# A change to a kernel

A Trainium2 kernel in Tile for eight cores. Each change is traced through the code before it is run; then its result is given, and at the end why.

## The inputs

From the reference program:

~~~python
D_MODEL = 2048
BATCH = 1
SEQ = 512
DEPTH = 1
GRID_W = 64
R_HEADS = 16
R_HEAD_DIM = 64
R_WIDTH = R_HEADS * R_HEAD_DIM
DECAY_LORA = 64
ICLR_LORA = 64
A_Q_HEADS = 16
A_KV_HEADS = 4
A_HEAD_DIM = 64
A_GROUP = A_Q_HEADS // A_KV_HEADS
A_WIDTH = A_Q_HEADS * A_HEAD_DIM
A_KV_WIDTH = A_KV_HEADS * A_HEAD_DIM
AXIS_DIM = A_HEAD_DIM // 2
Q_BLOCK = 128
ROPE_THETA = 10000.0
N_BRANCHES = 2
NORM_EPS = 1e-6
GN_EPS = 64e-5
SHIFT_SIZES = (R_WIDTH, R_WIDTH, R_WIDTH, 2 * DECAY_LORA, 2 * ICLR_LORA)
SHIFT_WIDTH = 3 * R_WIDTH + 2 * DECAY_LORA + 2 * ICLR_LORA
REST_SIZES = (R_WIDTH, A_WIDTH, A_KV_WIDTH, A_KV_WIDTH, A_WIDTH, N_BRANCHES * D_MODEL)
D_IN = SHIFT_WIDTH + 2 * R_WIDTH // 2 * 1 + 2 * A_WIDTH + 2 * A_KV_WIDTH + N_BRANCHES * D_MODEL - R_WIDTH + R_WIDTH // 1 * 0
kernel_name = "hybrid_rwkv7_axial_gqa_gated_block"
_first_inputs = setup_float32
_narrow_inputs = setup_float32
~~~

The reference program's inputs, by name, type and shape, before any split over the cores:

~~~text
x: bfloat16 [1, 512, 2048]
norm_g: bfloat16 [1, 2048]
w_in: bfloat16 [1, 2048, 11008]
shift_mu: bfloat16 [1, 2, 3328]
w0: bfloat16 [1, 2, 1024]
w_up: bfloat16 [1, 2, 64, 1024]
a0: bfloat16 [1, 2, 1024]
a_up: bfloat16 [1, 2, 64, 1024]
k_k: bfloat16 [1, 1024]
k_a: bfloat16 [1, 1024]
r_k: bfloat16 [1, 1024]
gn_w: bfloat16 [1, 1024]
gn_b: bfloat16 [1, 1024]
q_norm_g: bfloat16 [1, 64]
k_norm_g: bfloat16 [1, 64]
w_branch_rwkv: bfloat16 [1, 1024, 2048]
w_branch_attn: bfloat16 [1, 1024, 2048]
w_out: bfloat16 [1, 2048, 2048]
final_norm_g: bfloat16 [2048]
~~~

## The kernel

This version passes the check below.

~~~python
from contextlib import ExitStack, nullcontext
import numpy as np
import ml_dtypes
import concourse.bass as bass
import concourse.tile as tile
from concourse import mybir
from concourse.libnrt import PhysicalAddress
from concourse.masks import make_identity
from concourse.kernels.custom_comms.operand import get_peer_info
from concourse.replica_groups import logical_to_physical_core_id
BF = mybir.dt.bfloat16
F32 = mybir.dt.float32
ACT = mybir.ActivationFunctionType
ALU = mybir.AluOpType
AX = mybir.AxisListType
ALL = ("core_a", "core_b", "hbm")
GROUPS = [list(range(8))]
T, D, KT = 512, 2048, 16
NC4 = 12
KDEC = float(np.exp(-0.5))
def input_shard_spec():
    return {
        "w0": (None, None, ALL),
        "w_up": (None, None, None, ALL),
        "a0": (None, None, ALL),
        "a_up": (None, None, None, ALL),
        "k_k": (None, ALL),
        "k_a": (None, ALL),
        "r_k": (None, ALL),
        "gn_w": (None, ALL),
        "gn_b": (None, ALL),
        "w_branch_rwkv": (None, None, ALL),
        "w_branch_attn": (None, None, ALL),
        "w_out": (None, None, ALL),
        "final_norm_g": (ALL,),
    }
def _constants():
    p = np.arange(128)
    ident = np.eye(128)
    blockones = (p[:, None] // 64 == p[None, :] // 64).astype(np.float64)
    center = ident - blockones / 64.0
    perm = np.zeros((128, 128))
    for i in range(64):
        perm[2 * i + 1, 2 * i] = -1.0
        perm[2 * i, 2 * i + 1] = 1.0
    low = (p[:, None] < 64).astype(np.float64)
    dup = low * (p[:, None] == p[None, :] % 64)
    dperm = np.concatenate([perm[:, 0:64], perm[:, 0:64]], axis=1) * low
    ones64 = low * np.ones((128, 128))
    q = p % 64
    f = np.arange(64)
    masks = []
    for d in range(2):
        before = (q[:, None] < f[None, :]) if d == 0 else (q[:, None] > f[None, :])
        upto = before | (q[:, None] == f[None, :])
        after = (q[:, None] > f[None, :]) if d == 0 else (q[:, None] < f[None, :])
        masks += [-1.0 * before, 1.0 * upto, -1.0 * after]
    eye = (q[:, None] == f[None, :]).astype(np.float64)
    cb = np.concatenate([ident, blockones, center, perm, dup, dperm, ones64] + masks + [eye], axis=1)
    t = np.arange(T)
    freqs = 10000.0 ** (-np.arange(0, 32, 2, dtype=np.float64) / 32.0)
    ang = np.concatenate([(t // 64)[:, None] * freqs, (t % 64)[:, None] * freqs], axis=1)
    pair = q // 2
    cs = np.concatenate([np.cos(ang)[:, pair].T, np.sin(ang)[:, pair].T], axis=1)
    fl = np.ones((8, 66))
    fl[0, 64] = fl[7, 65] = 0.0
    return cb.astype(ml_dtypes.bfloat16), cs.astype(np.float32), fl.astype(np.float32)
def kernel(tc, ins, outs):
    nc = tc.nc
    V, A, G, PE, SP = nc.vector, nc.scalar, nc.gpsimd, nc.tensor, nc.sync
    x, w_in, out = ins["x"], ins["w_in"], outs[0]
    pid = nc.partition_id()
    cb_np, cs_np, fl_np = _constants()
    cb_d = nc.inline_tensor(cb_np, name="cbt")
    cs_d = nc.inline_tensor(cs_np, name="cst")
    fl_d = nc.inline_tensor(fl_np, name="flt")
    stack = ExitStack()
    with stack:
        sb = stack.enter_context(tc.sbuf_pool(name="sb", bufs=1))
        mmp = stack.enter_context(tc.psum_pool(name="mm", bufs=2))
        axp = stack.enter_context(tc.psum_pool(name="aux", bufs=3))
        atp = stack.enter_context(tc.psum_pool(name="atp", bufs=2))
        ptp = stack.enter_context(tc.psum_pool(name="ptp", bufs=1))
        def S(shape, name, dt=BF, tag=None, bufs=None):
            if tag is None:
                return sb.tile(shape, dt, name=name)
            return sb.tile(shape, dt, name=name, tag=tag, bufs=bufs)
        def aux(shape, dt=F32):
            return axp.tile(shape, dt, name="aux", tag="aux")
        def mmt():
            return mmp.tile([128, T], F32, name="mm", tag="mm")
        def att(shape, dt=F32):
            return atp.tile(shape, dt, name="att", tag="att")
        xw = S([66, D], "xw", tag="c4", bufs=NC4)
        flag = S([66, 1], "flag", F32)
        prow_g = S([16, 128], "prow_g")
        prow = S([10, 128], "prow")
        prow2 = S([11, 128], "prow2")
        mu = ins["shift_mu"]
        ident0 = S([128, 128], "ident0")
        make_identity(nc, ident0[:])
        ET = mybir.EngineType
        phase1 = ExitStack()
        phase1.enter_context(tc.manual_schedule(engines={ET.SP, ET.PE, ET.Activation, ET.DVE}))
        def after(bi, other):
            tc.add_manual_dep(bi.ins, getattr(other, "ins", other).name, mybir.DependencyInfo(
                mybir.DependencyClass.Sync, mybir.DependencyReason.DATA), reason="dma order")
        A.preload_act_table_set("natural_log_exp_and_others")
        junk = S([128, 1024], "junk", tag="f2", bufs=8)
        junk2 = S([128, 1024], "junk2", tag="f2", bufs=8)
        gate = [None]
        def loadw(name, parts, eng=SP):
            n = sum(c for _, c in parts)
            t = S([128, KT, n], name, tag="c4", bufs=NC4)
            o = 0
            for col, c in parts:
                bi = eng.dma_start(out=t[:, :, o:o + c],
                                   in_=w_in[0, :, bass.ds(col, c)].rearrange("(k p) c -> p k c", p=128))
                if gate[0] is not None:
                    after(bi, gate[0])
                o += c
            return t
        def load2(name, rows, nk=KT, eng=SP):
            ts = []
            for i in range(nk // 8):
                t = S([128, 8, 256], f"{name}{i}", tag="c4", bufs=NC4)
                bi = eng.dma_start(out=t[:], in_=rows[i * 1024:(i + 1) * 1024].rearrange("(k p) c -> p k c", p=128))
                if gate[0] is not None:
                    after(bi, gate[0])
                ts.append(t)
            return ts
        w_lora = load2("w_lora", w_in[0, 0:1024, 3072:3328], 8)
        SP.dma_start(out=xw[0:64, :], in_=x[0, bass.ds(pid * 64, 64), :])
        SP.dma_start(out=prow_g[:], in_=ins["norm_g"][0, :].rearrange("(a p) -> a p", p=128))
        SP.dma_start(out=flag[:], in_=fl_d[bass.ds(pid, 1), :].rearrange("o p -> p o"))
        A.dma_start(out=xw[64:65, :], in_=x[0, bass.ds((pid * 64 + (T - 1)) % T, 1), :])
        A.dma_start(out=xw[65:66, :], in_=x[0, bass.ds((pid * 64 + 64) % T, 1), :])
        for i in range(2):
            m3 = mu[0, i, 0:3072].rearrange("(j r c) -> j r c", j=3, r=8)
            A.dma_start(out=prow[3 * i:3 * i + 3, :], in_=m3[:, bass.ds(pid, 1), :].rearrange("j r c -> j (r c)"))
            A.dma_start(out=prow[6 + 2 * i:8 + 2 * i, :], in_=mu[0, i, 3072:3328].rearrange("(j c) -> j c", j=2))
        w_lora += load2("w_lorb", w_in[0, 1024:2048, 3072:3328], 8)
        w_k = loadw("w_k", [(pid * 128 + 1024, 128)])
        upw = S([128, 2, 128], "upw")
        G.dma_start(out=prow2[0:2, :], in_=ins["w0"][0])
        G.dma_start(out=prow2[2:4, :], in_=ins["a0"][0])
        for i, nm in enumerate(["k_k", "k_a", "r_k", "gn_w", "gn_b"]):
            G.dma_start(out=prow2[4 + i:5 + i, :], in_=ins[nm][0:1, :])
        for j, nm in enumerate(["q_norm_g", "k_norm_g"]):
            G.dma_start(out=prow2[9 + j:10 + j, :].rearrange("o (e c) -> o e c", e=2),
                        in_=ins[nm][0:1, :].unsqueeze(1).to_broadcast([1, 2, 64]))
        G.dma_start(out=upw[:, 0, :], in_=ins["w_up"][0].rearrange("d r c -> (d r) c"))
        G.dma_start(out=upw[:, 1, :], in_=ins["a_up"][0].rearrange("d r c -> (d r) c"))
        epsx = S([128, 1], "epsx", F32)
        V.memset(epsx[:], 1e-6)
        epsgn = S([128, 1], "epsgn", F32)
        V.memset(epsgn[:], 64e-5)
        ln220 = S([128, 1], "ln220", F32)
        V.memset(ln220[:], float(10.0 * np.log(2.0)))
        gT = S([128, 16], "gT", F32)
        pg = aux([128, 16], BF)
        PE.transpose(pg[:], prow_g[:], ident0[0:16, 0:16])
        V.tensor_copy(gT[:], pg[:])
        ssx = S([66, 2], "ssx", F32)
        rsx = S([66, 1], "rsx", F32)
        dg = S([66, 66], "dg")
        A.activation(junk[0:66, :], xw[:, 0:1024], ACT.Square, accum_out=ssx[:, 0:1])
        V.scalar_tensor_tensor(junk2[0:66, :], xw[:, 1024:2048], 1.0, xw[:, 1024:2048], ALU.mult, ALU.mult, accum_out=ssx[:, 1:2])
        V.tensor_tensor(rsx[:], ssx[:, 0:1], ssx[:, 1:2], ALU.add)
        A.activation(rsx[:], rsx[:], ACT.Ln, scale=1.0 / D, bias=epsx[0:66, :])
        A.activation(rsx[:], rsx[:], ACT.Exp, scale=-0.5)
        V.tensor_scalar(dg[:], ident0[0:66, 0:66], rsx[:], flag[:], ALU.mult, ALU.mult)
        hown = S([128, KT, 64], "hown", tag="f2", bufs=8)
        hedge = S([128, KT, 2], "hedge")
        for g in range(4):
            pt = aux([128, 4, 66])
            for k4 in range(4):
                k = g * 4 + k4
                PE.matmul(pt[:, k4, :], xw[:, k * 128:(k + 1) * 128], dg[:], start=True, stop=True)
            gs = slice(g * 4, g * 4 + 4)
            if g < 3:
                V.tensor_tensor(hown[:, gs, :], pt[:, :, 0:64], gT[:, gs].unsqueeze(2).to_broadcast([128, 4, 64]), ALU.mult)
            else:
                for k4 in range(4):
                    A.activation(hown[:, g * 4 + k4, :], pt[:, k4, 0:64], ACT.Copy, scale=gT[:, g * 4 + k4:g * 4 + k4 + 1])
            V.tensor_tensor(hedge[:, gs, :], pt[:, :, 64:66], gT[:, gs].unsqueeze(2).to_broadcast([128, 4, 2]), ALU.mult)
        NQ = 4
        hq = [S([128, 8, KT // NQ, 64], f"hq{i}") for i in range(NQ)]
        lall = S([128, 8, 128], "lall")
        oa_all = S([128, 8, T], "oa_all")
        or_all = [S([128, 8, 256], f"or_all{i}") for i in range(2)]
        PAT = "R p f -> S p R f"
        cc1 = phase1.enter_context(tc.collective(replica_groups=GROUPS, shared_outs=[t[:] for t in hq + [lall, oa_all] + or_all], sems=NQ + 4))
        for q in range(NQ):
            kq = KT // NQ
            cc1.remote_dma_broadcast_einops(hq[q][:].rearrange("p r k t -> p r (k t)"),
                                            hown[:, q * kq:(q + 1) * kq, :].rearrange("p k t -> p (k t)"),
                                            remote_sem=cc1.sems[q], repeat=PAT)
            cc1.wait_inc(cc1.sems[q], 16, acquire=[hq[q][:]])
        gate[0] = cc1.last_trigger
        w_r = loadw("w_r", [(pid * 128, 128)])
        def proj(ps, w, r0=0, nr=8, c0_=0, cn=128, run=1):
            for k in range(KT):
                wk = w[k // 8][:, k % 8, c0_:c0_ + cn] if isinstance(w, list) else w[:, k, c0_:c0_ + cn]
                with tc.high_priority() if k % run else nullcontext():
                    PE.matmul(ps.rearrange("p (r t) -> p r t", t=64), wk, hq[k // kq][:, r0:r0 + nr, k % kq, :],
                              start=(k == 0), stop=(k == KT - 1))
        ps_l = aux([128, 2, 66])
        for j in range(2):
            for k in range(KT):
                wk = w_lora[k // 8][:, k % 8, 128 * j:128 * j + 128]
                PE.matmul(ps_l[:, j, 1:65], wk, hown[:, k, :], start=(k == 0), stop=(k == KT - 1))
            for k in range(KT):
                wk = w_lora[k // 8][:, k % 8, 128 * j:128 * j + 128]
                PE.matmul(ps_l[:, j, 0:66:65], wk, hedge[:, k, :], start=(k == 0), stop=(k == KT - 1))
        A.preload_act_table_set("exp_and_others")
        par = S([128, 21], "par", F32)
        pp = att([128, 10], BF)
        PE.transpose(pp[:], prow[:], ident0[0:10, 0:10])
        V.tensor_copy(par[:, 0:10], pp[:])
        def pc(i):
            return par[:, i:i + 1]
        c0 = S([128, 5], "c0", F32)
        V.tensor_tensor(c0[:, 3:5], par[:, 6:8], par[:, 8:10], ALU.add)
        V.tensor_scalar(c0[:, 3:5], c0[:, 3:5], -1.0, 1.0, ALU.mult, ALU.add)
        lsh = S([128, 2, 64], "lsh", F32)
        lown = S([128, 2, 64], "lown")
        for j in range(2):
            A.activation(lsh[:, j, :], ps_l[:, j, 1:65], ACT.Copy, scale=c0[:, 3 + j:4 + j])
        for j in range(2):
            V.scalar_tensor_tensor(lsh[:, j, :], ps_l[:, j, 0:64], pc(6 + j), lsh[:, j, :], ALU.mult, ALU.add)
            dst = lsh if j == 0 else lown
            V.scalar_tensor_tensor(dst[:, j, :], ps_l[:, j, 2:66], pc(8 + j), lsh[:, j, :], ALU.mult, ALU.add)
        A.activation(lown[:, 0, :], lsh[:, 0, :], ACT.Tanh)
        V.tensor_tensor(c0[:, 0:3], par[:, 0:3], par[:, 3:6], ALU.add)
        V.tensor_scalar(c0[:, 0:3], c0[:, 0:3], -1.0, 1.0, ALU.mult, ALU.add)
        cc1.remote_dma_broadcast_einops(lall[:], lown[:].rearrange("p j t -> p (j t)"), remote_sem=cc1.sems[NQ], repeat=PAT)
        cc1.wait_inc(cc1.sems[NQ], 16, acquire=[lall[:]])
        gate[0] = cc1.last_trigger
        cb = S([128, cb_np.shape[1]], "cb")
        SP.dma_start(out=cb[:], in_=cb_d[:, :])
        ident, blockones, center, perm = (cb[:, i * 128:(i + 1) * 128] for i in range(4))
        dup, dperm, ones64 = (cb[0:64, i * 128:(i + 1) * 128] for i in range(4, 7))
        m0 = 7 * 128
        maskT = [cb[:, m0 + 192 * d: m0 + 192 * d + 128] for d in range(2)]
        maskN = [cb[:, m0 + 192 * d + 128: m0 + 192 * d + 192] for d in range(2)]
        eye = cb[:, m0 + 384: m0 + 448]
        w_v = loadw("w_v", [(pid * 128 + 2048, 128)])
        smk = S([128, T + 64], "smk")
        G.memset(smk[:], 1.0)
        G.memset(smk[:].rearrange("p (n t) -> p n t", t=64)[:, :, 0:1], 0.0)
        smask = [smk[:, 0:T], smk[:, 1:T + 1]]
        sh = [S([128, T], f"sh{j}", F32, tag="f2", bufs=8) for j in range(3)]
        shb = [S([128, T], f"shb{j}") for j in range(3)]
        rb, kb, vb = shb
        v3 = lambda t: t[:].rearrange("p (n t) -> p n t", t=64)
        def shift(j, ps):
            A.activation(sh[j][:], ps[:], ACT.Copy, scale=c0[:, j:j + 1])
            V.scalar_tensor_tensor(sh[j][:, 1:T], ps[:, 0:T - 1], pc(j), sh[j][:, 1:T], ALU.mult, ALU.add)
            V.scalar_tensor_tensor(shb[j][:, 0:T - 1], ps[:, 1:T], pc(3 + j), sh[j][:, 0:T - 1], ALU.mult, ALU.add)
            V.tensor_copy(shb[j][:, T - 1:T], sh[j][:, T - 1:T])
        lws, thas, cums, E1, e2s, ar, bt, kt_, keff = [], [], [], [], [], [], [], [], []
        ps_k = mmt()
        proj(ps_k[:], w_k)
        pp2 = att([128, 12], BF)
        PE.transpose(pp2[:, 0:11], prow2[:], ident0[0:11, 0:11])
        V.tensor_copy(par[:, 10:21], pp2[:, 0:11])
        half = S([128, 6], "half", F32)
        V.tensor_scalar(half[:, 0:4], par[:, 10:14], 0.5, None, ALU.mult)
        V.tensor_scalar(half[:, 4:5], pc(15), 0.5, None, ALU.mult)
        V.tensor_scalar(half[:, 5:6], pc(15), -0.5, 1.0, ALU.mult, ALU.add)
        qg8 = S([128, 1], "qg8", F32)
        V.tensor_scalar(qg8[:], pc(19), 0.125, None, ALU.mult)
        pws, pas = [], []
        for d in range(2):
            rows = slice(64 * d, 64 * d + 64)
            pw = aux([128, T])
            PE.matmul(pw[:].rearrange("p (r t) -> p r t", r=8), upw[rows, 0, :], lall[rows, :, 0:64], start=True, stop=True)
            pws.append(pw)
        for d in range(2):
            rows = slice(64 * d, 64 * d + 64)
            pa = aux([128, T])
            PE.matmul(pa[:].rearrange("p (r t) -> p r t", r=8), upw[rows, 1, :], lall[rows, :, 64:128], start=True, stop=True)
            pas.append(pa)
        w_q = loadw("w_q", [(pid * 128 + 4352, 128)])
        kvh = pid // 2
        w_kv = loadw("w_kv", [(kvh * 64 + 5376, 64), (kvh * 64 + 5632, 64)])
        cs = S([128, 2 * T], "cs", F32, tag="PTc", bufs=1)
        after(SP.dma_start(out=cs[:], in_=cs_d[:, :]), gate[0])
        cosT, sinT = cs[:, 0:T], cs[:, T:2 * T]
        shift(1, ps_k)
        for d in range(2):
            lw = S([128, T], f"lw{d}", F32, tag="f2", bufs=8)
            A.activation(lw[:], pws[d][:], ACT.Tanh, scale=0.5, bias=half[:, d:d + 1])
            lws.append(lw)
        ksqr = S([128, T], "ksqr", tag="b1", bufs=8)
        A.activation(ksqr[:], kb[:], ACT.Square, scale=pc(14))
        for d in range(2):
            tha = S([128, T], f"tha{d}", tag="b1", bufs=8)
            A.activation(tha[:], pas[d][:], ACT.Tanh, scale=0.5, bias=half[:, 2 + d:3 + d])
            thas.append(tha)
        inv = [S([128, T], f"inv{i}", F32, tag="f2", bufs=8) for i in range(3)]
        pkk = aux([128, T])
        PE.matmul(pkk[:], blockones, ksqr[:], start=True, stop=True)
        ps_r = mmt()
        proj(ps_r[:], w_r)
        for d in range(2):
            V.tensor_scalar(lws[d][:], lws[d][:], -0.5 * KDEC, -0.5 * KDEC, ALU.mult, ALU.add)
            cum = S([128, T], f"cum{d}", F32, tag="f2", bufs=8)
            if d == 0:
                V.tensor_tensor_scan(cum[:], smask[0], lws[d][:], 0.0, ALU.mult, ALU.add)
                V.tensor_scalar(inv[0][:], pkk[:], 1e-24, None, ALU.max)
            else:
                V.tensor_tensor_scan(cum[:, ::-1], smk[:, T:0:-1], lws[d][:, ::-1], 0.0, ALU.mult, ALU.add)
            cums.append(cum)
            e1 = S([128, 8, 65], f"e1{d}")
            G.memset(e1[:, :, 64 * d:64 * d + 1], 1.0)
            E1.append(e1)
            e2s.append(S([128, T], f"e2{d}", tag="b1", bufs=8))
        A.preload_act_table_set("natural_log_exp_and_others")
        A.activation(inv[0][:], inv[0][:], ACT.Ln, scale=float(2.0 ** 20))
        A.activation(inv[0][:], inv[0][:], ACT.Exp, scale=-0.5, bias=ln220[:])
        kkn = S([128, T], "kkn")
        V.scalar_tensor_tensor(kkn[:], kb[:], pc(14), inv[0][:], ALU.mult, ALU.mult)
        for d in range(2):
            o = 1 - d
            A.activation(E1[d][:, :, o:o + 64], v3(cums[d]), ACT.Exp)
            A.activation(e2s[d][:], cums[d][:], ACT.Exp, scale=-1.0)
        for d in range(2):
            o = 1 - d
            tha, e1, e2 = thas[d], E1[d], e2s[d]
            inc, exc = e1[:, :, o:o + 64], e1[:, :, 1 - o:65 - o]
            ar_d = S([128, 2, 8, 64], f"ar{d}")
            sg = S([128, T], f"sg{d}", tag="b1", bufs=8)
            V.tensor_scalar(sg[:], tha[:], 0.5, 0.5, ALU.mult, ALU.add)
            bt_d = S([128, T], f"bt{d}")
            V.tensor_tensor(sg[:], sg[:], kkn[:], ALU.mult)
            V.tensor_tensor(bt_d[:], sg[:], e2[:], ALU.mult)
            V.tensor_tensor(ar_d[:, 0], v3(kkn), exc, ALU.mult)
            if d == 0:
                shift(0, ps_r)
            V.tensor_tensor(ar_d[:, 1], v3(rb), inc, ALU.mult)
            ke = S([128, T], f"ke{d}")
            G.tensor_scalar(ke[:], tha[:], half[:, 4:5], half[:, 5:6], ALU.mult, ALU.add)
            G.tensor_tensor(ke[:], ke[:], kb[:], ALU.mult)
            kt_d = S([128, T], f"kt{d}")
            (V if d == 0 else G).tensor_tensor(kt_d[:], ke[:], e2[:], ALU.mult)
            ar.append(ar_d); bt.append(bt_d); kt_.append(kt_d); keff.append(ke)
        phase1.close()
        w_zr = loadw("w_zr", [(pid * 128 + 3328, 128)])
        w_za = loadw("w_za", [(pid * 128 + 5888, 128)])
        w_ga = load2("w_ga", w_in[0, :, bass.ds(pid * 256 + 8960, 256)])
        w_gr = load2("w_gr", w_in[0, :, bass.ds(pid * 256 + 6912, 256)])
        (wb_a,) = load2("wb_a", ins["w_branch_attn"][0], 8)
        (wb_r,) = load2("wb_r", ins["w_branch_rwkv"][0], 8)
        w_o = load2("w_o", ins["w_out"][0])
        xo = S([128, 4, 256], "xo")
        after(SP.dma_start(out=xo[:], in_=x[0, :, bass.ds(pid * 256, 256)].rearrange("(i p) c -> p i c", p=128)), gate[0])
        gf = S([128, 256], "gf")
        after(SP.dma_start(out=gf[:], in_=ins["final_norm_g"][:].unsqueeze(0).to_broadcast([128, 256])), gate[0])
        vt = S([128, 4, 128], "vt")
        RW = [S([128, 2, 2, 4, 2, 64], f"RW{d}", tag="rw4", bufs=4) for d in range(2)]
        RH = [t[:, 0] for t in RW]
        WUs = [t[:, 1] for t in RW]
        btt = [S([128, 4, 128], f"btt{d}") for d in range(2)]
        ktt = [S([128, 4, 128], f"ktt{d}") for d in range(2)]
        def tr4(srcs):
            p_ = aux([128, 4, 128], BF)
            for b in range(4):
                PE.transpose(p_[:, b, :], srcs(b), ident)
            return p_
        O_loc = S([128, 8, 64], "oloc", F32)
        Rp = [S([128, 8, 64], f"Rp{d}") for d in range(2)]
        PTm = [S([128, 8, 64], f"PTm{d}") for d in range(2)]
        Qh = [S([128, 8, 64], f"Qh{d}", F32) for d in range(2)]
        units = [(h, b, cp) for b in range(4) for cp in range(2) for h in range(2)]
        dunits = [(h, b, cp) for h in range(2) for b in range(4) for cp in range(2)]
        AM, KM, NM, XT = [], [], [], []
        for d in range(2):
            ar_d, bt_d, kt_d = ar[d], bt[d], kt_[d]
            AK = S([128, 2, 2, 4, 2, 64], f"AK{d}", tag="rw4", bufs=4)
            AM_d, KM_d = AK[:, 0], AK[:, 1]
            N_d = S([128, 2, 4, 64], f"N{d}", tag=f"P{d}", bufs=2)
            hs = lambda h: slice(64 * h, 64 * h + 64)
            pBA = [aux([128, 4, 2, 64]) for _ in range(2)]
            for h, b, cp in units:
                n = 2 * b + cp
                PE.matmul(pBA[h][hs(cp), b, :, :], bt_d[hs(h), n * 64:n * 64 + 64], ar_d[hs(h), :, n, :], start=True, stop=True)
            for h in range(2):
                V.tensor_tensor(AM_d[:, h].rearrange("p b s t -> p b (s t)"), pBA[h][:].rearrange("p b s t -> p b (s t)"),
                                maskT[d].unsqueeze(1).to_broadcast([128, 4, 128]), ALU.mult)
            pAB = [aux([128, 4, 64]) for _ in range(2)]
            for h, b, cp in units:
                n = 2 * b + cp
                PE.matmul(pAB[h][hs(cp), b, :], ar_d[hs(h), 0, n, :], bt_d[hs(h), n * 64:n * 64 + 64], start=True, stop=True)
            for h in range(2):
                V.tensor_tensor(N_d[:, h], pAB[h][:], maskN[d].unsqueeze(1).to_broadcast([128, 4, 64]), ALU.mult)
            pKA = [aux([128, 4, 2, 64]) for _ in range(2)]
            for h, b, cp in units:
                n = 2 * b + cp
                PE.matmul(pKA[h][hs(cp), b, :, :], kt_d[hs(h), n * 64:n * 64 + 64], ar_d[hs(h), :, n, :], start=True, stop=True)
            for h in range(2):
                A.copy(KM_d[:, h], pKA[h][:])
                kv_ = KM_d[:, h].rearrange("p b s t -> p b (s t)")
                G.tensor_tensor(kv_, kv_, maskT[d].unsqueeze(1).to_broadcast([128, 4, 128]), ALU.mult)
            AM.append(AM_d); KM.append(KM_d); NM.append(N_d)
            p_ = tr4(lambda b: ar_d[:, 0, 2 * b:2 * b + 2, :].rearrange("p n t -> p (n t)"))
            A.copy(RH[d][:, :, :, 0, :].rearrange("p h b k -> p b h k"), p_[:].rearrange("p b (h k) -> p b h k", h=2))
            p_ = tr4(lambda b: bt_d[:, b * 128:(b + 1) * 128])
            A.copy(btt[d][:], p_[:])
            p_ = tr4(lambda b: kt_d[:, b * 128:(b + 1) * 128])
            A.copy(ktt[d][:], p_[:])
        ps_v = mmt()
        proj(ps_v[:], w_v)
        shift(2, ps_v)
        p_ = tr4(lambda b: vb[:, b * 128:(b + 1) * 128])
        A.copy(vt[:], p_[:])
        hs = lambda h: slice(64 * h, 64 * h + 64)
        cur = []
        for d in range(2):
            X0 = S([128, 2, 4, 64], f"X{d}_0", tag=f"X{d}", bufs=2)
            V.tensor_tensor(X0[:].rearrange("p h b t -> p (h b) t"), AM[d][:, :, :, 0, :].rearrange("p h b t -> p (h b) t"),
                            eye.unsqueeze(1).to_broadcast([128, 8, 64]), ALU.add)
            cur.append((NM[d][:], AM[d][:, :, :, 0, :], X0))
        for j in range(5):
            for d in range(2):
                Pc, PTc, Xc = cur[d]
                pP = aux([128, 2, 4, 64])
                for h, b, cp in dunits:
                    PE.matmul(pP[hs(cp), h, b, :], PTc[hs(cp), h, b, :], Pc[hs(cp), h, b, :], start=True, stop=True)
                Pn = S([128, 2, 4, 64], f"P{d}_{j}", tag=f"P{d}", bufs=2)
                A.copy(Pn[:], pP[:])
                PTn = None
                if j < 4:
                    pPT = aux([128, 2, 4, 64])
                    for h, b, cp in dunits:
                        PE.matmul(pPT[hs(cp), h, b, :], Pc[hs(cp), h, b, :], PTc[hs(cp), h, b, :], start=True, stop=True)
                    PTn_t = S([128, 2, 4, 64], f"PT{d}_{j}", tag=f"PT{d}", bufs=2)
                    (A.copy if d == 0 else V.tensor_copy)(PTn_t[:], pPT[:])
                    PTn = PTn_t[:]
                pX = aux([128, 2, 4, 64])
                for h, b, cp in dunits:
                    PE.matmul(pX[hs(cp), h, b, :], Pn[hs(cp), h, b, :], Xc[hs(cp), h, b, :], start=True, stop=True)
                Xn = S([128, 2, 4, 64], f"X{d}_{j + 1}", tag=f"X{d}", bufs=2)
                V.tensor_tensor(Xn[:], pX[:], Xc[:], ALU.add)
                cur[d] = (Pn[:], PTn, Xn)
        for d in range(2):
            pZ = aux([128, 2, 4, 64])
            for h, b, cp in dunits:
                PE.matmul(pZ[hs(cp), h, b, :], KM[d][hs(cp), h, b, 0, :], vt[hs(cp), b, hs(h)], start=True, stop=True)
            A.copy(RH[d][:, :, :, 1, :], pZ[:])
        Sst = [S([128, 8, 64], f"Sst{d}") for d in range(2)]
        for d in range(2):
            XTd, WU = cur[d][2], WUs[d]
            for h in range(2):
                pW = aux([128, 4, 2, 64])
                for b in range(4):
                    for cp in range(2):
                        PE.matmul(pW[hs(cp), b, :, :], XTd[hs(cp), h, b, :], RH[d][hs(cp), h, b, :, :], start=True, stop=True)
                if h == 0:
                    A.copy(WU[:, h], pW[:])
                else:
                    V.tensor_copy(WU[:, h], pW[:])
        pair = lambda t: t.rearrange("p (b c) t -> p b c t", c=2)
        Dcs = []
        for d in range(2):
            WU = WUs[d]
            pRP = [aux([128, 2, 4, 64]) for _ in range(2)]
            for b in range(4):
                for h in range(2):
                    for cp in range(2):
                        PE.matmul(pRP[cp][hs(h), 0, b, :], WU[hs(cp), h, b, 0, :], AM[d][hs(cp), h, b, 1, :], start=True, stop=True)
                        PE.matmul(pRP[cp][hs(h), 1, b, :], WU[hs(cp), h, b, 0, :], btt[d][hs(cp), b, hs(h)], start=True, stop=True)
            dcol = 64 if d == 0 else 0
            Dcs.append(pair(E1[d][:, :, dcol:dcol + 1]))
            for cp in range(2):
                V.tensor_tensor(pair(PTm[d][:])[:, :, cp, :], eye.unsqueeze(1).to_broadcast([128, 4, 64]), pRP[cp][:, 1], ALU.subtract)
                V.tensor_tensor(pair(Rp[d][:])[:, :, cp, :], pair(ar[d][:, 1])[:, :, cp, :], pRP[cp][:, 0], ALU.subtract)
        orders = [list(range(8)), list(range(7, -1, -1))]
        Ol_v = pair(O_loc[:])
        for d in range(2):
            WU = WUs[d]
            pQO = [aux([128, 2, 4, 64]) for _ in range(2)]
            for b in range(4):
                for h in range(2):
                    for cp in range(2):
                        U0 = WU[hs(cp), h, b, 1, :]
                        vv = vt[hs(cp), b, hs(h)]
                        PE.matmul(pQO[cp][hs(h), 0, b, :], btt[d][hs(cp), b, hs(h)], U0, start=True, stop=False)
                        PE.matmul(pQO[cp][hs(h), 0, b, :], ktt[d][hs(cp), b, hs(h)], vv, start=False, stop=True)
                        PE.matmul(pQO[cp][hs(h), 1, b, :], U0, AM[d][hs(cp), h, b, 1, :], start=True, stop=False)
                        PE.matmul(pQO[cp][hs(h), 1, b, :], vv, KM[d][hs(cp), h, b, 1, :], start=False, stop=True)
            for cp in range(2):
                V.tensor_tensor(pair(Qh[d][:])[:, :, cp, :], pQO[cp][:, 0], Dcs[d][:, :, cp, :].to_broadcast([128, 4, 64]), ALU.mult)
                if d == 0:
                    A.copy(Ol_v[:, :, cp, :], pQO[cp][:, 1])
                else:
                    V.tensor_tensor(Ol_v[:, :, cp, :], pQO[cp][:, 1], Ol_v[:, :, cp, :], ALU.add)
            V.tensor_copy(Sst[d][:, orders[d][1], :], Qh[d][:, orders[d][0], :])
        for i in range(1, 7):
            for d in range(2):
                n, nx = orders[d][i], orders[d][i + 1]
                dcol = 64 if d == 0 else 0
                pS = aux([128, 64])
                for h in range(2):
                    PE.matmul(pS[hs(h), :], PTm[d][hs(h), n, :], Sst[d][hs(h), n, :], start=True, stop=True)
                V.scalar_tensor_tensor(Sst[d][:, nx, :], pS[:], E1[d][:, n, dcol:dcol + 1], Qh[d][:, n, :], ALU.mult, ALU.add)
        kes = S([128, T], "kes", tag="b1", bufs=8)
        G.tensor_tensor(kes[:], keff[0][:], keff[1][:], ALU.add)
        G.tensor_tensor(kes[:], kes[:], rb[:], ALU.mult)
        rkb = S([128, 128], "rkb")
        G.tensor_scalar(rkb[:], blockones, pc(16), None, ALU.mult)
        pcf = aux([128, T])
        PE.matmul(pcf[:], rkb[:], kes[:], start=True, stop=True)
        cvb = S([128, T], "cvb", F32)
        V.tensor_tensor(cvb[:], pcf[:], vb[:], ALU.mult)
        V.tensor_scalar(cvb[:], cvb[:], pc(18), None, ALU.add)
        ps_q = mmt()
        proj(ps_q[:], w_q, run=4)
        qg = S([128, T], "qg", tag="b1", bufs=8)
        qsq = S([128, T], "qsq", tag="b1", bufs=8)
        A.activation(qsq[:], ps_q[:], ACT.Square)
        A.activation(qg[:], ps_q[:], ACT.Copy, scale=qg8[:])
        ps_kv = mmt()
        proj(ps_kv[:], w_kv, run=2)
        kg = S([64, T], "kg", tag="b1", bufs=8)
        ksq = S([64, T], "ksq", tag="b1", bufs=8)
        va = S([128, T], "va")
        A.activation(ksq[:], ps_kv[0:64, :], ACT.Square)
        A.activation(kg[:], ps_kv[0:64, :], ACT.Copy, scale=par[0:64, 20:21])
        V.tensor_copy(va[64:128, :], ps_kv[64:128, :])
        for i, (lhs, sq) in ((1, (blockones, qsq)), (2, (ones64, ksq))):
            p_ = att([128, T])
            PE.matmul(p_[:], lhs, sq[:], start=True, stop=True)
            A.activation(inv[i][:], p_[:], ACT.Ln, scale=1.0 / 64, bias=epsx[:])
            A.activation(inv[i][:], inv[i][:], ACT.Exp, scale=-0.5)
        rot = []
        for i, (lhs1, lhs2, src, nm) in enumerate(((None, perm, qg, "q"), (dup, dperm, kg, "k"))):
            t1 = S([128, T], f"rt1{nm}", F32, tag="f2", bufs=8)
            t2 = S([128, T], f"rt2{nm}", F32, tag="f2", bufs=8)
            ro = S([128, T], f"ro{nm}")
            if lhs1 is None:
                G.tensor_tensor(t1[:], src[:], cosT, ALU.mult)
            else:
                p1 = att([128, T])
                PE.matmul(p1[:], lhs1, src[:], start=True, stop=True)
                V.tensor_tensor(t1[:], p1[:], cosT, ALU.mult)
            p2 = att([128, T])
            PE.matmul(p2[:], lhs2, src[:], start=True, stop=True)
            V.tensor_tensor(t2[:], p2[:], sinT, ALU.mult)
            G.tensor_tensor(t1[:], t1[:], t2[:], ALU.add)
            G.tensor_tensor(ro[:], t1[:], inv[1 + i][:], ALU.mult)
            rot.append(ro)
        qr, kr = rot
        vat = S([128, 4, 64], "vat")
        pv = att([128, 4, 64], BF)
        for c in range(4):
            PE.transpose(pv[:, c, :], va[64:128, c * 128:(c + 1) * 128], ident[64:128, 64:128])
        V.tensor_copy(vat[:], pv[:])
        PT = S([128, 2, 4, T], "PT", tag="PTc", bufs=1)
        def score(i):
            qt, e = i // 2, i % 2
            rows = slice(64 * e, 64 * e + 64)
            psc = att([128, T])
            PE.matmul(psc[:], qr[rows, qt * 128:(qt + 1) * 128], kr[rows, :], start=True, stop=True)
            return psc
        psc_next = score(0)
        for i in range(8):
            qt, e = i // 2, i % 2
            psc = psc_next
            nm = sb.tile([128, 1], F32, name=f"nm{i}")
            V.tensor_reduce(nm[:], psc[:], AX.X, ALU.max, negate=True)
            pe_ = S([128, T], f"pe{i}", tag="pe", bufs=3)
            sm = sb.tile([128, 1], F32, name=f"sm{i}")
            A.activation(pe_[:], psc[:], ACT.Exp, bias=nm[:], accum_out=sm[:])
            if i < 7:
                psc_next = score(i + 1)
            V.reciprocal(sm[:], sm[:])
            V.tensor_scalar(pe_[:], pe_[:], sm[:], None, ALU.mult)
            if e == 0:
                p_ = ptp.tile([128, 2, 4, 128], BF, name="pt", tag="pt")
            for c in range(4):
                PE.transpose(p_[:, e, c, :], pe_[:, c * 128:(c + 1) * 128], ident)
            (A.copy if e else V.tensor_copy)(PT[:, e, :, qt * 128:(qt + 1) * 128], p_[:, e])
        silu = []
        for nm, w in (("r", w_zr), ("a", w_za)):
            ps = mmt()
            proj(ps[:], w, run=4)
            th = S([128, T], "th" + nm, tag="b1", bufs=8)
            z = S([128, T], "z" + nm, tag="b1", bufs=8)
            s_ = S([128, T], "s" + nm)
            last_th = A.activation(th[:], ps[:], ACT.Tanh, scale=0.5)
            V.tensor_scalar(z[:], ps[:], 0.5, None, ALU.mult)
            V.scalar_tensor_tensor(s_[:], th[:], 1.0, z[:], ALU.add, ALU.mult)
            silu.append(s_)
        szr, sza = silu
        after(A.preload_act_table_set("natural_log_exp_and_others"), last_th)
        pO = aux([128, 8, 64])
        for n in range(8):
            for h in range(2):
                ds_ = [d for d in range(2) if not (d == 0 and n == 0) and not (d == 1 and n == 7)]
                for i, d in enumerate(ds_):
                    PE.matmul(pO[hs(h), n, :], Sst[d][hs(h), n, :], Rp[d][hs(h), n, :], start=(i == 0), stop=(i == len(ds_) - 1))
        wkv = S([128, T], "wkv", tag="b1", bufs=8)
        V.tensor_tensor(wkv[:], pO[:].rearrange("p n t -> p (n t)"), O_loc[:].rearrange("p n t -> p (n t)"), ALU.add)
        pcn = aux([128, T])
        PE.matmul(pcn[:], center, wkv[:], start=True, stop=True)
        xsq = S([128, T], "xsq", tag="b1", bufs=8)
        A.activation(xsq[:], pcn[:], ACT.Square)
        pvr = aux([128, T])
        pvr_mm = PE.matmul(pvr[:], blockones, xsq[:], start=True, stop=True)
        grs = S([128, T], "grs", F32, tag="f2", bufs=8)
        A.activation(grs[:], pvr[:], ACT.Ln, scale=1.0 / 64, bias=epsgn[:])
        gn_exp = A.activation(grs[:], grs[:], ACT.Exp, scale=-0.5)
        gnv = S([128, T], "gnv", F32, tag="f2", bufs=8)
        V.tensor_tensor(gnv[:], pcn[:], grs[:], ALU.mult)
        V.scalar_tensor_tensor(gnv[:], gnv[:], pc(17), cvb[:], ALU.mult, ALU.add)
        orr = S([128, T], "orr", tag="b1", bufs=8)
        V.tensor_tensor(orr[:], gnv[:], szr[:], ALU.mult)
        for i in range(2):
            cc1.remote_dma_broadcast_einops(or_all[i][:], orr[:, i * 256:(i + 1) * 256], remote_sem=cc1.sems[NQ + 2 + i], repeat=PAT)
            cc1.wait_inc(cc1.sems[NQ + 2 + i], 16, acquire=[or_all[i][:]])
        po = att([128, T])
        for c in range(4):
            for e in range(2):
                PE.matmul(po[hs(e), :], vat[:, c, :], PT[:, e, c, :], start=(c == 0), stop=(c == 3))
        oa = S([128, T], "oa", tag="b1", bufs=8)
        V.tensor_tensor(oa[:], po[:], sza[:], ALU.mult)
        cc1.remote_dma_broadcast_einops(oa_all[:], oa[:], remote_sem=cc1.sems[NQ + 1], repeat=PAT)
        cc1.wait_inc(cc1.sems[NQ + 1], 16, acquire=[oa_all[:]])
        W2 = 258
        mg_all = [S([128, 8, 256], f"mgall{i}", tag="c4", bufs=NC4) for i in range(4)]
        yall = [S([128, 8, W2], f"yall{i}", tag="rw4", bufs=4) for i in range(4)]
        for t in yall:
            G.memset(t[:], 0.0)
        cc2 = stack.enter_context(tc.collective(replica_groups=GROUPS, shared_outs=[t[:] for t in mg_all + yall], sems=8))
        def gather2(i, dst, src):
            cc2.remote_dma_broadcast_einops(dst, src, remote_sem=cc2.sems[i], repeat=PAT)
            cc2.wait_inc(cc2.sems[i], 16, acquire=[dst])
        def to_root(i, dst, src):
            with tc.high_priority():
                for arm in tc.SwitchCoreId([mybir.EngineType.Pool], n=128):
                    rank = arm.logical % 8
                    chip = [PhysicalAddress.from_phys(logical_to_physical_core_id(arm.logical - rank + r, arm.node_id_4)) for r in range(8)]
                    peers = [get_peer_info(c, chip[0]) for c in chip]
                    me = peers[rank]
                    cc2.remote_dma(dst[:, rank, :], src, remote_sem=cc2.sems[i], pid=me.peer_pid, routing_id=me.peer_routing_id, dma_engine_mask=me.peer_dma_mask)
                    if rank == 0:
                        cc2.wait_inc(cc2.sems[i], sum(bin(p.peer_dma_mask).count("1") for p in peers), acquire=[dst])
        def gates(hf):
            out_ = []
            for nm, w in (("a", w_ga), ("r", w_gr)):
                ps = mmt()
                for m in range(2):
                    proj(ps[:, m * 256:(m + 1) * 256], w, 4 * hf, 4, c0_=m * 128, run=4)
                g_ = S([128, 2, 256], f"g{nm}{hf}")
                A.copy(g_[:], ps[:].rearrange("p (m t) -> p m t", m=2))
                with tc.issue_after(gn_exp.ins):
                    last = A.activation(g_[:], g_[:], ACT.Tanh, scale=0.5)
                V.tensor_scalar(g_[:], g_[:], 0.5, 0.5, ALU.mult, ALU.add)
                out_.append(g_)
            return out_, last
        def branches(hf, ga, gr):
            pa_ = mmt()
            for m in range(2):
                for k in range(8):
                    PE.matmul(pa_[:, m * 256:(m + 1) * 256], wb_a[:, k, m * 128:(m + 1) * 128], oa_all[:, k, hf * 256:(hf + 1) * 256],
                              start=(k == 0), stop=(k == 7))
            ma = S([128, 2, 256], f"ma{hf}")
            V.tensor_tensor(ma[:], pa_[:].rearrange("p (m t) -> p m t", m=2), ga[:], ALU.mult)
            pr_ = mmt()
            for i in range(2):
                for m in range(2):
                    for k in range(8):
                        PE.matmul(pr_[:, i * 256 + m * 128:i * 256 + (m + 1) * 128], wb_r[:, k, m * 128:(m + 1) * 128],
                                  or_all[hf][:, k, i * 128:(i + 1) * 128], start=(k == 0), stop=(k == 7))
                mr = S([128, 2, 128], f"mr{hf}{i}", tag="mr", bufs=2)
                mg = S([128, 2, 128], f"mg{hf}{i}")
                t_ = slice(i * 128, (i + 1) * 128)
                V.tensor_tensor(mr[:], pr_[:, i * 256:(i + 1) * 256].rearrange("p (m t) -> p m t", m=2), gr[:, :, t_], ALU.mult)
                V.tensor_tensor(mg[:], mr[:], ma[:, :, t_], ALU.add)
                gather2(2 * hf + i, mg_all[2 * hf + i][:], mg[:].rearrange("p m t -> p (m t)"))
        def outp(i):
            py = aux([128, 256])
            for k in range(KT):
                PE.matmul(py[:], mg_all[i][:, k // 2, (k % 2) * 128:(k % 2) * 128 + 128], w_o[k // 8][:, k % 8, :], start=(k == 0), stop=(k == KT - 1))
            y = S([128, 256], f"y{i}", F32, tag="f2", bufs=8)
            ys = S([128, 256], f"ys{i}", F32, tag="f2", bufs=8)
            msg = S([128, W2], f"msg{i}")
            V.tensor_tensor(y[:], py[:], xo[:, i, :], ALU.add)
            sy = S([128, 1], f"sy{i}", F32)
            A.activation(ys[:], y[:], ACT.Square, accum_out=sy[:])
            V.tensor_copy(msg[:, 256:257], sy[:])
            V.tensor_tensor(msg[:, 257:258], sy[:], msg[:, 256:257], ALU.subtract)
            V.tensor_tensor(msg[:, 0:256], y[:], gf[:], ALU.mult)
            to_root(4 + i, yall[i][:], msg[:])
        (ga0, gr0), _ = gates(0)
        (ga1, gr1), last_th = gates(1)
        after(A.preload_act_table_set("natural_log_exp_and_others"), last_th)
        branches(0, ga0, gr0)
        branches(1, ga1, gr1)
        def fin(i):
            tok = slice(i * 128, (i + 1) * 128)
            st = S([128, 1], f"st{i}", F32)
            V.tensor_reduce(st[:], yall[i][:, :, 256:258], AX.XY, ALU.add)
            A.activation(st[:], st[:], ACT.Ln, scale=1.0 / D, bias=epsx[:])
            A.activation(st[:], st[:], ACT.Exp, scale=-0.5)
            fo = S([128, 8, 256], f"fo{i}", tag="c4", bufs=NC4)
            V.tensor_scalar(fo[:], yall[i][:, :, 0:256], st[:], None, ALU.mult)
            SP.dma_start(out=out[0, tok, :].rearrange("p (r c) -> p r c", r=8), in_=fo[:])
        with tc.manual_schedule(engines={ET.DVE, ET.Activation, ET.SP, ET.Pool}):
            outp(0)
            outp(1)
            fin(0)
            outp(2)
            fin(1)
            outp(3)
            fin(2)
            fin(3)
~~~

## The check

Each version is built for the chip and then run in the instruction-level simulator with its race detector on. The run must end, and the outputs must be finite and agree with the reference within bounds. A version can fail by a data race, a semaphore race, a deadlock, NaN or inf, wrong values, a read of memory that it has not written, or a refusal by the build. The simulator fills memory that was never written with NaN and refuses most reads of bytes that still belong to an earlier tile. Tile gives a tile its slot at its first write; tiles of one tag take their slots in the order in which the code first writes them, while other ready work may be reordered; a deadlock over slots is found when the kernel is built.

## Change 1, to the kernel above

~~~diff
--- before.py
+++ after.py
@@ -10,6 +10,7 @@
 from concourse.replica_groups import logical_to_physical_core_id
 BF = mybir.dt.bfloat16
 F32 = mybir.dt.float32
+U16 = mybir.dt.uint16
 ACT = mybir.ActivationFunctionType
 ALU = mybir.AluOpType
 AX = mybir.AxisListType
@@ -595,6 +596,14 @@
             silu.append(s_)
         szr, sza = silu
         after(A.preload_act_table_set("natural_log_exp_and_others"), last_th)
+        po = att([128, T])
+        for c in range(4):
+            for e in range(2):
+                PE.matmul(po[hs(e), :], vat[:, c, :], PT[:, e, c, :], start=(c == 0), stop=(c == 3))
+        oa = S([128, T], "oa", tag="b1", bufs=8)
+        V.tensor_tensor(oa[:], po[:], sza[:], ALU.mult)
+        cc1.remote_dma_broadcast_einops(oa_all[:], oa[:], remote_sem=cc1.sems[NQ + 1], repeat=PAT)
+        cc1.wait_inc(cc1.sems[NQ + 1], 16, acquire=[oa_all[:]])
         pO = aux([128, 8, 64])
         for n in range(8):
             for h in range(2):
@@ -620,19 +629,11 @@
         for i in range(2):
             cc1.remote_dma_broadcast_einops(or_all[i][:], orr[:, i * 256:(i + 1) * 256], remote_sem=cc1.sems[NQ + 2 + i], repeat=PAT)
             cc1.wait_inc(cc1.sems[NQ + 2 + i], 16, acquire=[or_all[i][:]])
-        po = att([128, T])
-        for c in range(4):
-            for e in range(2):
-                PE.matmul(po[hs(e), :], vat[:, c, :], PT[:, e, c, :], start=(c == 0), stop=(c == 3))
-        oa = S([128, T], "oa", tag="b1", bufs=8)
-        V.tensor_tensor(oa[:], po[:], sza[:], ALU.mult)
-        cc1.remote_dma_broadcast_einops(oa_all[:], oa[:], remote_sem=cc1.sems[NQ + 1], repeat=PAT)
-        cc1.wait_inc(cc1.sems[NQ + 1], 16, acquire=[oa_all[:]])
         W2 = 258
         mg_all = [S([128, 8, 256], f"mgall{i}", tag="c4", bufs=NC4) for i in range(4)]
-        yall = [S([128, 8, W2], f"yall{i}", tag="rw4", bufs=4) for i in range(4)]
+        yall = [S([128, 8, W2], f"yall{i}", U16, tag="rw4", bufs=4) for i in range(4)]
         for t in yall:
-            G.memset(t[:], 0.0)
+            G.memset(t[:], 0)
         cc2 = stack.enter_context(tc.collective(replica_groups=GROUPS, shared_outs=[t[:] for t in mg_all + yall], sems=8))
         def gather2(i, dst, src):
             cc2.remote_dma_broadcast_einops(dst, src, remote_sem=cc2.sems[i], repeat=PAT)
@@ -660,7 +661,7 @@
                 V.tensor_scalar(g_[:], g_[:], 0.5, 0.5, ALU.mult, ALU.add)
                 out_.append(g_)
             return out_, last
-        def branches(hf, ga, gr):
+        def attn_branch(hf, ga):
             pa_ = mmt()
             for m in range(2):
                 for k in range(8):
@@ -668,6 +669,8 @@
                               start=(k == 0), stop=(k == 7))
             ma = S([128, 2, 256], f"ma{hf}")
             V.tensor_tensor(ma[:], pa_[:].rearrange("p (m t) -> p m t", m=2), ga[:], ALU.mult)
+            return ma
+        def rwkv_branch(hf, ma, gr):
             pr_ = mmt()
             for i in range(2):
                 for m in range(2):
@@ -686,27 +689,25 @@
                 PE.matmul(py[:], mg_all[i][:, k // 2, (k % 2) * 128:(k % 2) * 128 + 128], w_o[k // 8][:, k % 8, :], start=(k == 0), stop=(k == KT - 1))
             y = S([128, 256], f"y{i}", F32, tag="f2", bufs=8)
             ys = S([128, 256], f"ys{i}", F32, tag="f2", bufs=8)
-            msg = S([128, W2], f"msg{i}")
+            msg = S([128, W2], f"msg{i}", U16)
             V.tensor_tensor(y[:], py[:], xo[:, i, :], ALU.add)
-            sy = S([128, 1], f"sy{i}", F32)
-            A.activation(ys[:], y[:], ACT.Square, accum_out=sy[:])
-            V.tensor_copy(msg[:, 256:257], sy[:])
-            V.tensor_tensor(msg[:, 257:258], sy[:], msg[:, 256:257], ALU.subtract)
-            V.tensor_tensor(msg[:, 0:256], y[:], gf[:], ALU.mult)
+            A.activation(ys[:], y[:], ACT.Square, accum_out=msg[:, 256:258].bitcast(F32))
+            V.tensor_tensor(msg[:, 0:256].bitcast(BF), y[:], gf[:], ALU.mult)
             to_root(4 + i, yall[i][:], msg[:])
         (ga0, gr0), _ = gates(0)
         (ga1, gr1), last_th = gates(1)
         after(A.preload_act_table_set("natural_log_exp_and_others"), last_th)
-        branches(0, ga0, gr0)
-        branches(1, ga1, gr1)
+        mas = [attn_branch(0, ga0), attn_branch(1, ga1)]
+        rwkv_branch(0, mas[0], gr0)
+        rwkv_branch(1, mas[1], gr1)
         def fin(i):
             tok = slice(i * 128, (i + 1) * 128)
             st = S([128, 1], f"st{i}", F32)
-            V.tensor_reduce(st[:], yall[i][:, :, 256:258], AX.XY, ALU.add)
+            V.tensor_reduce(st[:], yall[i][:, :, 256:258].bitcast(F32), AX.XY, ALU.add)
             A.activation(st[:], st[:], ACT.Ln, scale=1.0 / D, bias=epsx[:])
             A.activation(st[:], st[:], ACT.Exp, scale=-0.5)
             fo = S([128, 8, 256], f"fo{i}", tag="c4", bufs=NC4)
-            V.tensor_scalar(fo[:], yall[i][:, :, 0:256], st[:], None, ALU.mult)
+            V.tensor_scalar(fo[:], yall[i][:, :, 0:256].bitcast(BF), st[:], None, ALU.mult)
             SP.dma_start(out=out[0, tok, :].rearrange("p (r c) -> p r c", r=8), in_=fo[:])
         with tc.manual_schedule(engines={ET.DVE, ET.Activation, ET.SP, ET.Pool}):
             outp(0)
~~~

### Trace

1. The diff, hunk by hunk.
 - `U16` is added as a dtype name.
 - The `po`/`oa` block and its `oa_all` broadcast (`cc1.sems[NQ + 1]`) move ahead of `pO`. This touches tags `att` and `b1`, and the order of cc1 broadcasts.
 - `yall` becomes U16 with tag `rw4` unchanged, and its memset value becomes integer 0.
 - `branches` is split into `attn_branch` and `rwkv_branch`. Tag `mm` is first written in a new order.
 - `msg` becomes U16, `sy` disappears, and the square sum goes straight into `msg[:, 256:258].bitcast(F32)`.
 - The calls become both attention branches, then both rwkv branches.
 - `fin` reads `yall` through bitcasts to F32 and BF.

2. Moved block, inputs. `po` reads `vat` and `PT`, and `oa` reads `sza`. `vat` is written by `V.tensor_copy(vat[:], pv[:])`. All of `PT` is written in the eight-trip score loop. `szr, sza = silu` stands just before the new place. Every name is bound and written before its first read.

3. Moved block, PSUM. Is a slot of `att` (2) free for `po`? The previous `att` tiles are the eight `psc`. Each is read by `V.tensor_reduce` and `A.activation(pe_...)` and then dead. `score(i + 1)` holds at most a second one, and after i=7 none remain. No `att` tile is written after `po`, so its place relative to `pO` (tag `aux`) costs nothing.
 Within `po`, e=0 writes partitions 0-63 and e=1 writes 64-127. Each group's `start` at c=0 clears only the quadrants it writes, as the Trainium skill's PSUM page states. The two interleaved groups therefore do not clear one another.

4. Moved block, tag `b1` with 8 slots. The first writes now run ksqr, tha0, tha1, e20, e21, sg0, sg1, kes, qg, qsq, kg, ksq, thr, zr, tha, za, oa, wkv, xsq, orr. The old tail was wkv, xsq, orr, oa.
 Could `oa` at position 17 wait on something behind it? At most eight earlier tiles hold slots, at latest qg through za. qg, qsq, kg and ksq die at the rotary and norm steps, which `oa` itself depends on through `PT`. The th and z tiles die at `s_`. None needs wkv.
 `wkv` now follows `oa`'s first write, and `oa` depends on softmax and `sza`, not on the recurrence. By `orr` the live tiles are oa, wkv or xsq, and orr, under eight. No cycle forms.

5. Moved block, cc1. Broadcast order was or_all0, or_all1, oa_all; it is now oa_all, or_all0, or_all1. Could a core wait for a send its peer issues later? Every core runs the same program, so all send oa first. Each destination has its own semaphore: NQ+1=5 for oa, 6 and 7 for the halves, within `sems=NQ + 4`=8. Each expects 16 once, so no increment can satisfy another wait. The block's wait moved with it, with `acquire=[oa_all[:]]`, and the reader in `attn_branch` still comes after it in the code.

6. ScalarE order. The preload of the log set follows `last_th`, and the moved block contains no activation. The `Ln`/`Exp` for `grs` and the `gn_exp` anchor for the gate tanh keep their relation. No table switch is displaced.

7. Branch split, tag `mm` with 2 slots. Order is gate a0, r0, a1, r1, then pa_(0), pa_(1), pr_(0), pr_(1). pa_(0) needs gate a1's or r1's bank, freed by its `A.copy` and so on. Before `pr_(0)` is written, pa_(0) or pa_(1) must be released; pa_(0)'s only reader is the `V.tensor_tensor(ma[:]...)` needing `ga0`. pa_(1) needs `ga1`, already computed in `gates(1)`. Two live banks are enough.
 `ma0` and `ma1` have separate names, so both may live while `rwkv_branch(0, ...)` runs. `mr` has 2 buffers with the same trips, and `mg` names are hf,i = 00..11. Gathers stay 0,1,2,3 on cc2 semaphores 0..3.

8. U16 sizes. A `yall` row is 258×2 = 516 bytes, and the tile is 8×516 = 4128 bytes per partition, as with BF. `rw4` does not grow. `msg` is likewise 516 bytes, and four 4-byte `sy` tiles are gone.

9. Is the F32 view legal? In `msg`, columns 256:258 start at byte 512, a multiple of 4, and become [128,1] F32. In `yall`, rank r starts at 516r+512: 512 for r=0, 2576 for r=4, 4124 for r=7, all multiples of 4. The view is [128,8,1] with step 129 words. The Trainium skill's SBUF page requires only element-size alignment, which holds given padded tile starts. The row length of 258 is even, so the step divides exactly.

10. Does `accum_out` into those bytes behave as `sy` did? It is an F32 [128,1] SBUF output on ScalarE, the same form as `sy`. The V multiply writes bytes 0..511 and the accumulator writes 512..515, so together they fill all 516 before `to_root` reads `msg[:]`. Different engines write disjoint bytes, and the send depends on both through the tile.

11. Transport and values. `remote_dma(dst[:, rank, :], src)` has U16 on both sides, 258 elements each, so no cast arises. Could raw F32 halves look like NaN? They are declared integer in transit and viewed as F32 only when reduced.
 Earlier the sum was carried as a BF high part plus residual, added by XY over 8×2. Now XY over 8×1 adds eight F32 sums, equal or more exact. The U16 memset of 0 gives zero bits, and `fo` reads the first 512 bytes as BF, matching what was written.

12. Ordering of `yall`. The memsets precede `cc2`, which owns `yall` as shared outs, and each `fin(i)` follows the wait on `cc2.sems[4 + i]` with `acquire=[dst]`. Ranks write separate 516-byte rows. Removing `sy` drops two V copies, and with them V's wait on ScalarE; the send now takes the dependence on ScalarE itself. In the manual schedule ScalarE needs `y` from V, and V's next multiply needs only `y` and `gf`. No circular wait results.

13. Weighing. No fault follows from the printed lines. The riskiest new access is the strided `yall[i][:, :, 256:258].bitcast(F32)`; its alignment is closed by `W2 = 258` and the 512-byte offset, and its bytes by the accumulator write into `msg`. The remaining doubt is a builder refusal of a bitcast on a sliced view, whose code is not printed. The forecast is that the version passes.

Verdict before the run: it passes the check (chance of passing: 85 in 100).

### Result

The version passed the check.

## Why change 1 passed

A near version produced NaN or inf:

~~~text
concourse.bass_interp.WorkerFailure: Worker process crashed during simulation: 2 (exit code 1), 5 (exit code 1), 6 (exit code 1), 7 (exit code 1), 8 (exit code 1)
Worker 2 raised bass_rust.NonfiniteError: msg2_2539 has 1 nan elements, 0.0030281007751937986%
(The other workers' errors are in this exception's `raised`, and on stderr.)
~~~

From that version to this one:

~~~diff
--- before.py
+++ after.py
@@ -11,4 +11,5 @@
 BF = mybir.dt.bfloat16
 F32 = mybir.dt.float32
+U16 = mybir.dt.uint16
 ACT = mybir.ActivationFunctionType
 ALU = mybir.AluOpType
@@ -631,7 +632,7 @@
         W2 = 258
         mg_all = [S([128, 8, 256], f"mgall{i}", tag="c4", bufs=NC4) for i in range(4)]
-        yall = [S([128, 8, W2], f"yall{i}", tag="rw4", bufs=4) for i in range(4)]
+        yall = [S([128, 8, W2], f"yall{i}", U16, tag="rw4", bufs=4) for i in range(4)]
         for t in yall:
-            G.memset(t[:], 0.0)
+            G.memset(t[:], 0)
         cc2 = stack.enter_context(tc.collective(replica_groups=GROUPS, shared_outs=[t[:] for t in mg_all + yall], sems=8))
         def gather2(i, dst, src):
@@ -689,8 +690,8 @@
             y = S([128, 256], f"y{i}", F32, tag="f2", bufs=8)
             ys = S([128, 256], f"ys{i}", F32, tag="f2", bufs=8)
-            msg = S([128, W2], f"msg{i}")
+            msg = S([128, W2], f"msg{i}", U16)
             V.tensor_tensor(y[:], py[:], xo[:, i, :], ALU.add)
             A.activation(ys[:], y[:], ACT.Square, accum_out=msg[:, 256:258].bitcast(F32))
-            V.tensor_tensor(msg[:, 0:256], y[:], gf[:], ALU.mult)
+            V.tensor_tensor(msg[:, 0:256].bitcast(BF), y[:], gf[:], ALU.mult)
             to_root(4 + i, yall[i][:], msg[:])
         (ga0, gr0), _ = gates(0)
@@ -707,5 +708,5 @@
             A.activation(st[:], st[:], ACT.Exp, scale=-0.5)
             fo = S([128, 8, 256], f"fo{i}", tag="c4", bufs=NC4)
-            V.tensor_scalar(fo[:], yall[i][:, :, 0:256], st[:], None, ALU.mult)
+            V.tensor_scalar(fo[:], yall[i][:, :, 0:256].bitcast(BF), st[:], None, ALU.mult)
             SP.dma_start(out=out[0, tok, :].rearrange("p (r c) -> p r c", r=8), in_=fo[:])
         with tc.manual_schedule(engines={ET.DVE, ET.Activation, ET.SP, ET.Pool}):
~~~

The easiest place to break is the four-byte square sum that `accum_out=msg[:, 256:258].bitcast(F32)` puts into two 2-byte columns. A finite fp32 value may have any low 16 bits. Read as bf16, a half whose eight exponent bits are all ones and whose fraction is nonzero is a NaN.

The near version declared `msg = S([128, W2], f"msg{i}")`, and `to_root(4 + i, yall[i][:], msg[:])` reads it with no bitcast, so those halves counted as bf16 elements. Its message, `msg2_2539 has 1 nan elements, 0.0030281007751937986%`, fits exactly: 128×258 = 33024 elements, and 1/33024 is that percentage. The instruction and the element are not named; likely it is the low half of one partition's sum. The rule is that the finite check, where it tests an operand that an instruction or a DMA reads, tests it in the dtype of the view it is read through; that is the tile's declared dtype only where the read takes no bitcast.

Here `msg = S([128, W2], f"msg{i}", U16)` leaves no bf16 reading of those halves, because the send reads `msg[:]` as integers. The `U16` in `yall` matches the send's dtype; at the receiver both versions read those columns only through `.bitcast(F32)`. The consumers restore the types: `yall[i][:, :, 256:258].bitcast(F32)` and `yall[i][:, :, 0:256].bitcast(BF)`.

By the code, the near version moved the same bytes and also reduced them as F32, so its stop looks like the checker's alone. Neither version has a chip run (not run).

The trace in hindsight. The forecast was right. Step 11 decided it: "declared integer in transit and viewed as F32 only when reduced". Step 9 supports it: 516r+512 gives 512, 2576 and 4124, all multiples of 4, with a step of 129 words.

Step 12 is false in "drops two V copies": one `V.tensor_copy` and one subtracting `V.tensor_tensor` went. Step 4 is false in its first-write order "qg, qsq, kg, ksq": the code writes `qsq` before `qg` and `ksq` before `kg`; `oa` is still 17th.

Step 13 ranked the strided bitcast as riskiest, while the near run stopped on a bf16 read of `msg`. The pass settles its open doubt: the build accepts these bitcasts on sliced views.

To carry over. When a change packs fp32 bits into a narrower tile through a bitcast, check the dtype of every view through which those bytes are read, the declared one where a read takes no bitcast, since this simulator tests finiteness by the view's dtype; also check that each fp32 start is a multiple of 4 bytes.
